# A change to a kernel

A Trainium2 kernel in raw Bass. Each change is traced through the code before it is run; then its result is given, and at the end why.

## The inputs

From the reference program:

~~~python
D_MODEL = 1024
BATCH = 1
SEQ = 256
DEPTH = 1
CHUNK = 64
MIX_W = D_MODEL
POOL_W = MIX_W // 2
CONV_W = MIX_W - POOL_W
POOL_WINDOWS = (2, 4, 8, 16)
N_POOL_GROUPS = len(POOL_WINDOWS)
POOL_GROUP_W = POOL_W // N_POOL_GROUPS
N_CONV_GROUPS = 4
CONV_K = 3
IN_PROJ_W = POOL_W + 3 * CONV_W
MEM_LEN = 256
N_XHEADS = 4
XHEAD_DIM = D_MODEL // N_XHEADS
N_EXPERTS = 32
TOP_K = 4
D_FF = D_MODEL
SWIGLU_LIMIT = 7.0
SWIGLU_ALPHA = 1.702
EXPERT_BLOCK = 256
RMS_EPS = 1e-5
kernel_name = "hybrid_pool_conv_xattn_moe_encoder"
_drawn_inputs = setup_inputs
def setup_inputs(seed: int = 0) -> dict:
    key = jax.random.key(seed)
    ks = jax.random.split(key, 24)
    f32 = jnp.float32
    nrm = lambda k, shape, scale: jax.random.normal(k, shape, f32) * scale
    gain = lambda k, shape: 1.0 + 0.05 * jax.random.normal(k, shape, f32)
    L = DEPTH
    return {
        "x": jax.random.normal(ks[0], (BATCH, SEQ, D_MODEL), f32),
        "mem": jax.random.normal(ks[1], (BATCH, MEM_LEN, D_MODEL), f32),
        "g_mix": gain(ks[2], (L, D_MODEL)),
        "w_in": nrm(ks[3], (L, D_MODEL, IN_PROJ_W), D_MODEL ** -0.5),
        "w_pool": nrm(ks[4], (L, N_POOL_GROUPS, POOL_GROUP_W, POOL_GROUP_W), POOL_GROUP_W ** -0.5),
        "pool_scale": 1.0 + 0.1 * jax.random.normal(ks[5], (L, POOL_W), f32),
        "conv_w": nrm(ks[6], (L, CONV_K, CONV_W), CONV_K ** -0.5),
        "w_out": nrm(ks[7], (L, MIX_W, D_MODEL), MIX_W ** -0.5),
        "g_xattn": gain(ks[8], (L, D_MODEL)),
        "g_mem": gain(ks[9], (L, D_MODEL)),
        "w_q": nrm(ks[10], (L, D_MODEL, D_MODEL), D_MODEL ** -0.5),
        "w_k": nrm(ks[11], (L, D_MODEL, D_MODEL), D_MODEL ** -0.5),
        "w_v": nrm(ks[12], (L, D_MODEL, D_MODEL), D_MODEL ** -0.5),
        "w_o": nrm(ks[13], (L, D_MODEL, D_MODEL), D_MODEL ** -0.5),
        "g_moe": gain(ks[14], (L, D_MODEL)),
        "w_router": nrm(ks[15], (L, D_MODEL, N_EXPERTS), D_MODEL ** -0.5),
        "b_router": nrm(ks[16], (L, N_EXPERTS), 0.01),
        "w_gate_up": nrm(ks[17], (L, N_EXPERTS, D_MODEL, 2 * D_FF), D_MODEL ** -0.5),
        "b_gate_up": nrm(ks[18], (L, N_EXPERTS, 2 * D_FF), 0.01),
        "w_down": nrm(ks[19], (L, N_EXPERTS, D_FF, D_MODEL), D_FF ** -0.5),
        "b_down": nrm(ks[20], (L, N_EXPERTS, D_MODEL), 0.01),
        "g_final": gain(ks[21], (D_MODEL,)),
    }
def setup_inputs(seed=0):
    import zlib
    import numpy as np
    out = dict(_drawn_inputs(seed))
    spreads = {}
    factors = {'g_xattn': 3.219,
     'g_mem': 4.112,
     'b_gate_up': 35.745,
     'b_down': 40.721,
     'g_moe': 2.812,
     'b_router': 7.214}
    for name, (base, spread) in spreads.items():
        noise = np.random.default_rng([zlib.crc32(name.encode()), seed]).standard_normal(out[name].shape)
        drawn = base * np.exp(spread * noise) if base else spread * noise
        out[name] = __import__('jax').numpy.asarray(drawn.astype(out[name].dtype))
    for name, factor in factors.items():
        out[name] = (out[name] * factor).astype(out[name].dtype)
    return out
~~~

## The kernel

This version passes the check below. Parts that the changes do not touch are left out, as marked.

~~~python
from contextlib import ExitStack
import numpy as np
import concourse.bass as bass
from concourse import mybir
F32 = mybir.dt.float32
F32R = mybir.dt.float32r
I32 = mybir.dt.int32
BF16 = mybir.dt.bfloat16
ALU = mybir.AluOpType
ACT = mybir.ActivationFunctionType
AX = mybir.AxisListType
P = 128
D = 1024
KC = D // P
SEQ = 256
TC = SEQ // P
HALF = 512
GROUPS = 4
WINDOWS = (2, 4, 8, 16)
PAD = max(WINDOWS)
CONV_K = 3
HEADS = 4
HEAD_DIM = D // HEADS
E = 32
PARTS = 3
TOP_K = 4
CAP = 64
ROUNDS = SEQ // CAP
LIMIT = 7.0
ALPHA = 1.702
EPS = 1e-5
FAR = 1e30
KB = 256
FRONT_RING = 8
CHUNK = 2048
BIG = 2 * CHUNK
GATE_UP, DOWN = 4, 2
PER_EXPERT = GATE_UP + DOWN
# ... lines 39 to 46 stand in the diff
N_ROWS = 40
A_BANK = dict(u0=0, u1=1, C0=2, v0=3, d0=0, C1=4, v1=5, pool0=1, d1=0, B0=2, pool1=3, B1=0, k0=1, k1=0, k2=2, k3=3,
              q0=4, q1=5, s0=0, q2=1, s1=2, q3=3, s2=4, s3=5, o0=0, o1=1, o2=0, o3=1, logits=0)
A_USES = list(A_BANK)
FIRST_AFTER_ROWS = {"C0": 0, "v0": 1, "C1": 2, "v1": 3, "k2": 0, "k3": 1, "q0": 2, "q1": 3}
T_USES = [["mem0", "x0", "x2", "scale", "h0", "h2", "P0", "P2", "g0", "g2"],
          ["vecm", "mem1", "vec", "x1", "x3", "h1", "h3", "P1", "P3", "g1", "g3"], ["mem2"], ["mem3"]]
HI_ORDER = [f"{name}{i}" for name in ("mem", "x", "h", "o") for i in range(4)]
def a_uses(bank, upto):
    return sum(A_BANK[n] == bank for n in A_USES[:A_USES.index(upto) + 1])
def t_use(name):
    b = [name in uses for uses in T_USES].index(True)
    return b, T_USES[b].index(name) + 1
def program(nc, x, mem, g_mix, w_in, w_pool, pool_scale, conv_w, w_out, g_xattn, g_mem, w_q, w_k,
            w_v, w_o, g_moe, w_router, b_router, w_gate_up, b_gate_up, w_down, b_down, g_final, out):
    with ExitStack() as ctx:
        def sb(name, shape, dt=F32):
            return ctx.enter_context(nc.sbuf_tensor(name, shape, dt))
        def sem(name):
            return ctx.enter_context(nc.semaphore(name))
        base = (nc.sbuf_base + 63) // 64 * 64
        sb("arena", [P, 214 * KB])
# ... lines 69 to 75 stand in the diff
        mix_hi, mix_lo = at("mix_hi", 80, [P, KC, SEQ], F32R), at("mix_lo", 88, [P, KC, SEQ], F32R)
        qT, probs = at("qT", 80, [P, KC, SEQ]), at("probs", 88, [P, TC, HEADS, SEQ])
        hn_hi, hn_lo = at("hn_hi", 96, [P, KC, SEQ], F32R), at("hn_lo", 104, [P, KC, SEQ], F32R)
        gT = at("gT", 96, [P, KC, SEQ])
        v_rows = at("v_rows", 112, [P, TC, D])
        z_pad = at("z_pad", 120, [P, 2, 2 + SEQ])
        zc = at("zc", 120, [P, GROUPS, SEQ], skip=520)
        mem_scale = at("mem_scale", 120, [P, SEQ], skip=520 + GROUPS * SEQ)
        probsT = at("probsT", 120, [P, HEADS, TC, SEQ])
        band = at("band", 128, [P, GROUPS, SEQ + P])
        wp_sb = at("wp_sb", 134, [P, GROUPS, P])
        kT = at("kT", 128, [P, KC, SEQ])
        mem_rows = at("mem_rows", 136, [P, TC, D])
        u_rows, dT = at("u_rows", 136, [P, 2, TC, SEQ]), at("dT", 140, [P, GROUPS, SEQ])
        h_rows, n_rows = at("h_rows", 144, [P, TC, D]), at("n_rows", 152, [P, TC, D])
        acc, out_rows = n_rows, h_rows
        c_buf = at("c_buf", 152, [P, 2, SEQ])
        bias_part = [at(f"bias_part{i}", 154 + 1.5 * i, [P, 3 * D // 4], BF16) for i in range(PARTS)]
        w_hi = [at(f"w_hi{i}", 160 + 4 * i, [P, CHUNK // 2], F32R) for i in range(HI_BUFS)]
        w_lo = [at(f"w_lo{i}", 176 + 4 * i, [P, CHUNK // 2], F32R) for i in range(LO_BUFS)]
        xg_sb = y_sb = at("xg_sb", 160, [P, HALF])
        xT = [at(f"xT{i}", 162 + 2 * i, [P, HALF]) for i in range(2)]
        g_sb = at("g_sb", 166, [P, SEQ])
        glu = act = at("glu", 167, [P, HALF])
        lin = at("lin", 169, [P, HALF])
        sig = actT = at("sig", 171, [P, HALF])
# ... lines 102 to 108 stand in the diff
        sel_rstd = sb("sel_rstd", [P, TC, CAP])
        expert_id = sb("expert_id", [PARTS * E, E + 2], BF16)
        ones = sb("ones", [P, P])
        slot_no = sb("slot_no", [P, CAP])
        frame_no = sb("frame_no", [P, PAD])
        vec_rows = sb("vec_rows", [N_ROWS, P])
        mem_gain_rows = sb("mem_gain_rows", [KC, P])
        vec = sb("vec", [P, N_ROWS + KC])
        gain_moe = sb("gain_moe", [P, KC])
        wr_sb = sb("wr_sb", [P, KC, E])
        br_sb = sb("br_sb", [P, E])
        stat = sb("stat", [P, 5, 4, TC])
        eps = sb("eps", [P, 1])
        warm = sb("warm", [P, 1])
        smax = sb("smax", [P, 4, HEADS, TC])
        qscale = sb("qscale", [P, 2, TC])
        lg = sb("lg", [P, TC, E + 8])
        top = sb("top", [P, TC, 8])
        marked = sb("marked", [P, TC, E + 8])
        mask = sb("mask", [P, TC, E])
        ex = sb("ex", [P, TC, E])
        small = sb("small", [P, 3, TC])
        gate = sb("gate", [P, TC, E + 1])
        place = sb("place", [P, TC, E + 1])
        cnt_i = sb("cnt_i", [1, E], I32)
        most_f = sb("most_f", [1, 1])
        most_i = sb("most_i", [1, 1], I32)
        ps = ctx.enter_context(nc.psum_tensor("ps", [P, 8, HALF], F32))
        bank_row = (2, 3, 4, 5)
        bank_t = (6, 7, 0, 1)
        bank_xg, bank_y = 2, 3
        slot_full = [sem(f"slot_full{i}") for i in range(FRONT_RING)]
        big_full = [sem(f"big_full{i}") for i in range(RING)]
        gain_in = sem("gain_in")
        x_in = [sem("x_in0"), sem("x_in1")]
        mem_in = [sem("mem_in0"), sem("mem_in1")]
        mem_gain_in, first_half_in, sel_rstd_ok = sem("mem_gain_in"), sem("first_half_in"), sem("sel_rstd_ok")
        vec_in, wp_in, wr_in, br_in, raw_in, bias_in, gfin_in = (
            sem(n) for n in ("vec_in", "wp_in", "wr_in", "br_in", "raw_in", "bias_in", "gfin_in"))
        w_hi_ok, w_lo_ok = sem("w_hi_ok"), sem("w_lo_ok")
        halves_used = sem("halves_used")
        chunks_used = sem("chunks_used")
        mem_rstd_ok, diag_ok = sem("mem_rstd_ok"), sem("diag_ok")
        hi_ok = sem("hi_ok")
        cleared, consts, counts_ok, banded = sem("cleared"), sem("consts"), sem("counts_ok"), sem("banded")
        bias_split = sem("bias_split")
        a_full, a_free = sem("a_full"), [sem(f"a_free{i}") for i in range(6)]
        t_full, t_free = ([sem(f"{n}{i}") for i in range(4)] for n in ("t_full", "t_free"))
        lg_full = sem("lg_full")
        row_full, row_free = sem("row_full"), sem("row_free")
        squares, root, scaled = sem("squares"), sem("root"), sem("scaled")
        mixed = sem("mixed")
        z_used = sem("z_used")
        h_added = sem("h_added")
        neg_max, exps, probs_ok = sem("neg_max"), sem("exps"), sem("probs_ok")
        route_neg, route_exp, masked = sem("route_neg"), sem("route_exp"), sem("masked")
        wr_gained = sem("wr_gained")
        qscale_ok = sem("qscale_ok")
        warmed = sem("warmed")
        ranked, counted, routed = sem("ranked"), sem("counted"), sem("routed")
        link = sem("link")
        step_link = sem("step_link")
        onehot_ok, sel_ok, selg_ok = sem("onehot_ok"), sem("sel_ok"), sem("selg_ok")
        xg_full, xg_ok, xT_full, xT_ok = sem("xg_full"), sem("xg_ok"), sem("xT_full"), sem("xT_ok")
        gT_full, g_ok = sem("gT_full"), sem("g_ok")
        glu_ok, sig_ok, act_ok = sem("glu_ok"), sem("sig_ok"), sem("act_ok")
        aT_full, aT_ok, y_ok = sem("aT_full"), sem("aT_ok"), sem("y_ok")
        sc_full, sc_added = sem("sc_full"), sem("sc_added")
        end_squares, end_link, stored = sem("end_squares"), sem("end_link"), sem("stored")
        end_root, end_out = sem("end_root"), sem("end_out")
        MIXED_FOR = (2, 2, 5, 5, 3, 3, 6, 6)
        block = ctx.enter_context(nc.Block())
        def columns(w, c):
            return w[0].rearrange("(k p) n -> p k n", p=P)[:, :, 256 * c:256 * (c + 1)]
        def rows(w, c):
            return w[0, 256 * c:256 * (c + 1), :].rearrange("(a p) n -> p a n", p=P)
        front = [("w_v", rows(w_v, c)) for c in range(4)]
        front += [("w_in", columns(w_in, b)) for b in W_IN_ORDER]
        front += [("w_out", rows(w_out, c)) for c in range(4)]
        front += [("w_k", columns(w_k, c)) for c in range(4)]
        front += [("w_q", columns(w_q, c)) for c in range(4)]
        front += [("w_o", rows(w_o, c)) for c in range(4)]
        first = {name: [n for n, _ in front].index(name) for name in ("w_in", "w_k", "w_out", "w_v", "w_q", "w_o")}
        u_chunks = (first["w_in"], first["w_in"] + 1)
        assert len(front) == FRONT
        def half_of(q, j):
            c = ring[:, q % FRONT_RING, :]
            if q in u_chunks:
                return c.rearrange("p (k n) -> p k n", k=KC)[:, 4 * j:4 * (j + 1), :]
            if front[q][0] in ("w_in", "w_k", "w_q"):
# ... lines 199 to 206 stand in the diff
        def a_complete(eng, name):
            if name in chunk_of:
                eng.wait_ge(halves_used, 2 * (chunk_of[name] + 1))
            else:
                eng.wait_ge(a_full, others.index(name) + 1)
            return ps[:, A_BANK[name], :], a_free[A_BANK[name]]
        def a_evicted(eng, name):
            eng.wait_ge(a_free[A_BANK[name]], a_uses(A_BANK[name], name))
        def row_complete(eng, use, i):
            if i < 3:
                eng.wait_ge(row_full, 3 * ("w_v", "w_out", "w_o").index(use) + i + 1)
# ... lines 218 to 231 stand in the diff
        def more_rounds(eng, most, body):
            k_reg = eng.alloc_register(f"rounds_{eng.engine.name}")
            eng.reg_mov(k_reg, 0)
            with eng.If(most > CAP):
                for b in range(1, ROUNDS):
                    with eng.Fori(0, E) as e:
                        with eng.If(eng.value_load(cnt_i[0:1, bass.ds(e, 1)], min_val=0, max_val=SEQ) > CAP * b):
                            k = eng.snap(k_reg, min_val=0, max_val=SEQ * TOP_K // CAP)
                            body(b, e, k)
                            eng.reg_add(k_reg, k_reg, 1)
# ... lines 242 to 247 stand in the diff
                if q == 2:
                    for c in range(TC):
                        sp.dma_start(h_rows[:, c, :], x[0, P * c:P * (c + 1), :]).then_inc(x_in[c], 16)
                if q == FRONT_RING:
                    sp.wait_ge(banded, GROUPS)
                    sp.dma_start(wp_sb[:], w_pool[0].rearrange("g c d -> c g d")).then_inc(wp_in, 16)
                    sp.dma_start(wr_sb[:], w_router[0].rearrange("(k p) e -> p k e", p=P)).then_inc(wr_in, 16)
                    sp.dma_start(br_sb[:], b_router[0].partition_broadcast(P)).then_inc(br_in, 16)
# ... lines 256 to 262 stand in the diff
                    sp.wait_ge(bias_split, 2 * PARTS - 1)
                    for i in range(PARTS):
                        part = bias[E * i:E * (i + 1), :]
                        sp.dma_start(part[:, 0:2 * D].rearrange("e (q n) -> e q n", q=4), bias_part[i][:, 0:HALF]) \
                            .then_inc(bias_in, 16)
                        sp.dma_start(part[:, 2 * D:].rearrange("e (q n) -> e q n", q=4), bias_part[i][:, HALF:]) \
                            .then_inc(bias_in, 16)
                dst = ring[:, q % FRONT_RING, :].rearrange("p (k n) -> p k n", k=src.shape[1])
                if q == 0:
# ... lines 272 to 279 stand in the diff
                elif slot == 4:
                    a_complete(sp, "k3")
                elif slot == 8:
                    a_complete(sp, "s3")
                elif slot == 5:
                    b, uses = t_use("P3")
                    sp.wait_ge(t_full[b], uses)
                elif slot == 7:
                    a_complete(sp, "o3")
                elif slot == 9:
# ... lines 290 to 307 stand in the diff
                    part = slice(half * HALF, (half + 1) * HALF)
                    sp.wait_ge(end_out, 2 * c + half + 1)
                    sp.dma_start(out[0, P * c:P * (c + 1), part], out_rows[:, c, part]).then_inc(stored, 16)
            sp.wait_ge(stored, 16 * TC * 2)
        @block.gpsimd
        def _(pool):
            pool.memset(ident[:], 0.0).then_inc(cleared, 1)
            pool.memset(tri[:], 1.0).then_inc(cleared, 1)
            pool.wait_ge(cleared, 2)
            pool.affine_select(out=ident[:], in_=ident[:], compare_op=ALU.not_equal, fill=1.0, base=0,
                               pattern=[[-1, P]], channel_multiplier=1).then_inc(consts, 1)
            pool.affine_select(out=tri[:], in_=tri[:], compare_op=ALU.is_gt, fill=0.0, base=0,
                               pattern=[[1, P]], channel_multiplier=-1).then_inc(consts, 1)
            pool.memset(ones[:], 1.0).then_inc(consts, 1)
            pool.memset(eps[:], EPS).then_inc(consts, 1)
            pool.iota(frame_no[:], pattern=[[1, PAD]], base=1, channel_multiplier=0,
                      allow_small_or_imprecise_dtypes=True).then_inc(consts, 1)
            pool.memset(expert_id[:, E:E + 2], 0.0).then_inc(consts, 1)
            pool.wait_ge(consts, 6)
            for i in range(PARTS):
                pool.tensor_copy(expert_id[E * i:E * (i + 1), 0:E], ident[E * i:E * (i + 1), E * i:E * (i + 1)]).then_inc(consts, 1)
                pool.wait_ge(consts, 6 + i + 1)
            pool.memset(z_pad[:, :, 0:2], 0.0).then_inc(consts, 1)
            pool.iota(slot_no[:], pattern=[[1, CAP]], base=1, channel_multiplier=0,
                      allow_small_or_imprecise_dtypes=True).then_inc(consts, 1)
            pool.memset(gate[:, :, E:E + 1], 0.0).then_inc(consts, 1)
            pool.memset(place[:, :, E:E + 1], 0.0).then_inc(consts, 1)
            pool.memset(lg[:, :, E:E + 8], -FAR).then_inc(consts, 1)
            steps = [0]
            def step(ins):
                steps[0] += 1
                ins.then_inc(cleared, 1)
                pool.wait_ge(cleared, 2 + steps[0])
            for g, w in enumerate(WINDOWS):
                inside, later = band[:, g, 0:SEQ], band[:, g, SEQ:SEQ + P]
                step(pool.memset(later, 1.0 / w))
                step(pool.memset(band[:, g, PAD:SEQ], 1.0 / w))
                pool.wait_ge(counts_ok, g + 1)
                for part, n in ((later, P), (inside, SEQ)):
                    step(pool.affine_select(out=part, in_=part, compare_op=ALU.is_ge, fill=0.0, base=0,
                                            pattern=[[1, n]], channel_multiplier=-1))
                    step(pool.affine_select(out=part, in_=part, compare_op=ALU.is_ge, fill=0.0, base=w - 1,
                                            pattern=[[-1, n]], channel_multiplier=1))
                step(pool.tensor_tensor(later, later, ident[:], ALU.subtract))
                pool.tensor_tensor(inside[:, 0:P], inside[:, 0:P], ident[:], ALU.subtract).then_inc(banded, 1)
            b, n = t_use("x3")
            pool.wait_ge(t_full[b], n)
            pool.wait_ge(raw_in, 32)
            for i in range(PARTS):
                if i:
                    pool.tensor_tensor(bias_raw[:], bias_raw[:], bias_part[i - 1][:], ALU.subtract).then_inc(bias_split, 1)
                    pool.wait_ge(bias_split, 2 * i)
                pool.tensor_copy(bias_part[i][:], bias_raw[:]).then_inc(bias_split, 1)
                pool.wait_ge(bias_split, 2 * i + 1)
        N_CONSTS = 11 + PARTS
        @block.tensor
        def _(pe):
            def t_begin(name):
                b, n = t_use(name)
                if n > 1:
                    pe.wait_ge(t_free[b], n - 1)
                return ps[:, bank_t[b], :], t_full[b]
            def transpose_rows(name, src, pair):
                bank, done = t_begin(f"{name}{pair}")
                for c in range(2):
                    for t in range(TC):
                        k = 2 * pair + c
                        mm = pe.transpose(bank[:, c * SEQ + t * P:c * SEQ + (t + 1) * P],
                                          src[:, t, k * P:(k + 1) * P], ident[:])
                mm.then_inc(done, 1)
            def keep_clock(n):
                for _ in range(n):
                    pe.matmul(ps[:, bank_row[3], 0:P], ident[:], ident[:], start=True, stop=True)
            def a_begin(name):
                bank = A_BANK[name]
                before = a_uses(bank, name) - 1
                if before:
                    pe.wait_ge(a_free[bank], before)
                if name in FIRST_AFTER_ROWS:
                    pe.wait_ge(row_free if name[0] in "Cv" else h_added, FIRST_AFTER_ROWS[name] + 1)
# ... lines 388 to 390 left out
            def column_half(bank, j, src_hi, src_lo):
                hi, lo = (w[:].rearrange("p (k n) -> p k n", k=KC) for w in split_half(j))
                pe.wait_ge(w_hi_ok, j + 1)
                for n, (w, src) in enumerate(((hi, src_hi), (hi, src_lo), (lo, src_hi))):
# ... lines 395 to 405 left out
            def project_u(i):
                bank = a_begin(f"u{i}")
                for f in range(2):
# ... lines 409 to 411 left out
                    for n, (w, src) in enumerate(((hi, hn_hi), (hi, hn_lo), (lo, hn_hi))):
# ... lines 413 to 431 left out
            def project_rows(use, k, src_hi, src_lo, last_use=None):
# ... lines 433 to 437 left out
                if k == KC - 1:
                    order.sort(key=lambda step: R_ORDER[use].index(step[1]))
# ... lines 440 to 459 left out
            for pair in range(4):
                transpose_rows("mem", mem_rows, pair)
            for k in range(KC):
# ... lines 463 to 469 left out
                if k in (4, 6):
                    pe.wait_ge(scaled, 1)
                    for pair in (k - 4, k - 3):
                        transpose_rows("x", n_rows, pair)
# ... lines 474 to 603 left out
                pe.wait_ge(xg_ok, s + 1)
                for j in range(4):
                    mm = pe.transpose(ps[:, bank_t[0], j * P:(j + 1) * P], xg_sb[:].rearrange("s (p a) -> s a p", a=4)[:, j, :], ident[:])
                mm.then_inc(xT_full, 1)
            def gate_up(s, par, wait_chunk, ahead=1, between=None):
                pe.wait_ge(onehot_ok, s + ahead)
                for bank in range(2):
                    for half in range(2):
                        pe.matmul(ps[CAP * half:CAP * (half + 1), bank, :], onehot[par][:],
                                  bias[:, bank * D + half * HALF:bank * D + (half + 1) * HALF], start=True, stop=False,
                                  skip_group_check=True)
                pe.wait_ge(xT_ok, s + ahead)
                for c in range(GATE_UP):
                    w = wait_chunk(c)
                    for a in range(2):
                        j = 2 * (c % 2) + a
                        lhsT = xT[par][:, j * P + CAP * (c // 2):j * P + CAP * (c // 2 + 1)]
                        for bank in range(2):
                            for half in range(2):
                                mm = pe.matmul(ps[CAP * half:CAP * (half + 1), bank, :], lhsT,
                                               w[:, a * CHUNK + bank * D + half * HALF:a * CHUNK + bank * D + (half + 1) * HALF],
                                               start=False, stop=(c == GATE_UP - 1 and a == 1), skip_group_check=True)
                    mm.then_inc(chunks_used, 1)
                    if c == 0 and between is not None:
                        between()
            def turn_gates(s, par, ahead=1):
                pe.wait_ge(selg_ok, s + ahead)
                for t in range(TC):
                    mm = pe.transpose(ps[:, bank_t[1], t * P:(t + 1) * P],
                                      selg[par][:, t, :, :].rearrange("p d s -> p (d s)"), ident[:])
                mm.then_inc(gT_full, 1)
            def turn_act(s):
                pe.wait_ge(act_ok, s + 1)
                pe.wait_ge(g_ok, s + 1)
                for j in range(4):
                    mm = pe.transpose(ps[:, bank_t[1], j * P:(j + 1) * P], act[:].rearrange("s (p r) -> s r p", r=4)[:, j, :], ident[:])
                mm.then_inc(aT_full, 1)
            def bias_down(par):
                for half in range(2):
                    pe.matmul(ps[CAP * half:CAP * (half + 1), bank_y, :], onehot[par][:],
                              bias[:, 2 * D + half * HALF:2 * D + (half + 1) * HALF], start=True, stop=False,
                              skip_group_check=True)
            def down(s, wait_chunk):
                pe.wait_ge(aT_ok, s + 1)
                for h in range(DOWN):
                    w = wait_chunk(GATE_UP + h)
                    for r in range(4):
                        lhsT = actT[:, r * P + CAP * h:r * P + CAP * (h + 1)]
                        for half in range(2):
                            mm = pe.matmul(ps[CAP * half:CAP * (half + 1), bank_y, :], lhsT,
                                           w[:, r * D + half * HALF:r * D + (half + 1) * HALF], start=False,
                                           stop=(h == DOWN - 1 and r == 3), skip_group_check=True)
                    mm.then_inc(chunks_used, 1)
            def scatter(s):
                pe.wait_ge(y_ok, s + 1)
                for t in range(TC):
                    for half in range(2):
                        rws = slice(CAP * half, CAP * (half + 1))
                        mm = pe.matmul(ps[:, (4 if t == 0 else 2) + half, :], g_sb[rws, t * P:(t + 1) * P],
                                       y_sb[rws, :], start=True, stop=True, skip_group_check=True)
                    mm.then_inc(sc_full, 1)
            gather(0)
            keep_clock(4)
            turn_tokens(0)
            pe.wait_ge(bias_in, 16 * 2 * PARTS)
            most = load_most(pe)
            for s in range(E):
                def ring_chunk(c, s=s):
                    return expert_chunk(pe, s * PER_EXPERT + c)
                def scatter_last(s=s):
                    if s > 0:
                        scatter(s - 1)
                gate_up(s, s % 2, ring_chunk, between=scatter_last)
                gather(s + 1)
                turn_gates(s, s % 2)
                bias_down(s % 2)
                turn_act(s)
                turn_tokens(s + 1)
                down(s, ring_chunk)
            scatter(E - 1)
# ... lines 684 to 691 stand in the diff
                turn_gates(s, 0, ahead=2)
                bias_down(0)
                turn_act(s)
                down(s, ring_chunk)
                scatter(s)
            more_rounds(pe, most, again)
        @block.scalar
        def _(act_e):
            def copy(dst, src, done):
                act_e.activation(dst, src, ACT.Copy).then_inc(done, 1)
            def fetch_table(fn):
                fetched[0] += 1
                act_e.activation(warm[:], ones[:, 0:1], fn).then_inc(warmed, 1)
                act_e.wait_ge(warmed, fetched[0])
            fetched = [0]
            def square(n, c, src, junk, done):
                act_e.activation(junk[:, c, :], src[:, c, :], ACT.Square, scale=D ** -0.5,
                                 accum_out=stat[:, n - 1, 0, c:c + 1]).then_inc(done, 1)
            def root_of(n):
                act_e.wait_ge(squares, TC * n)
                act_e.activation(stat[:, n - 1, 1, :], stat[:, n - 1, 0, :], ACT.Sqrt, bias=eps[:]).then_inc(root, 1)
            def t_out(name, fn):
                b, n = t_use(name)
                act_e.wait_ge(t_full[b], n)
                fn(ps[:, bank_t[b], :], t_free[b])
            def with_gain(dst, row, pair):
                def fn(bank, done):
                    for c in range(2):
                        k = 2 * pair + c
                        ins = act_e.activation(dst[:, k, :], bank[:, c * SEQ:(c + 1) * SEQ], ACT.Copy,
                                               scale=vec[:, row + k:row + k + 1])
                    ins.then_inc(done, 1)
                return fn
            def a_out(name, dst):
                bank, done = a_complete(act_e, name)
                copy(dst, bank.rearrange("p (a b) -> p a b", a=2), done)
            def hi(*halves):
                for j in halves:
                    if j == 0:
                        act_e.wait_ge(first_half_in, 16)
                    elif j == 1 or j % 2 == 0:
                        act_e.wait_ge(slot_full[j // 2 % FRONT_RING], 16 * (j // 2 // FRONT_RING + 1))
                    if j >= HI_BUFS:
                        act_e.wait_ge(halves_used, j - HI_BUFS + 1)
                    src = half_of(j // 2, j % 2)
                    copy(w_hi[j % HI_BUFS][:].rearrange("p (k n) -> p k n", k=src.shape[1]), src, w_hi_ok)
            def hi_tiles(name, pair, dst, row):
                t_out(f"{name}{pair}", lambda bank, done: with_gain(dst, row, pair)(bank, hi_ok))
            rows_of = [(ROW_MIX, g_mix[0].rearrange("(c p) -> c p", p=P)),
                       (ROW_XATTN, g_xattn[0].rearrange("(c p) -> c p", p=P)),
                       (ROW_MOE, g_moe[0].rearrange("(c p) -> c p", p=P)),
                       (ROW_POOL, pool_scale[0].rearrange("(c p) -> c p", p=P)),
                       (ROW_CONV, conv_w[0].rearrange("k (c p) -> (k c) p", p=P))]
            act_e.dma_start(mem_gain_rows[:], g_mem[0].rearrange("(c p) -> c p", p=P)).then_inc(mem_gain_in, 16)
            for r, src in rows_of:
                act_e.dma_start(vec_rows[r:r + src.shape[0], :], src).then_inc(vec_in, 16)
            act_e.wait_ge(consts, 4)
            fetch_table(ACT.Sqrt)
            t_out("vecm", lambda bank, done: copy(vec[:, ROW_MEM:ROW_MEM + KC], bank[:, 0:KC], done))
            act_e.wait_ge(t_free[1], 1)
            hi_tiles("mem", 0, mn_hi, ROW_MEM), hi_tiles("mem", 1, mn_hi, ROW_MEM)
            hi(0)
            hi_tiles("mem", 2, mn_hi, ROW_MEM), hi_tiles("mem", 3, mn_hi, ROW_MEM)
            hi(1, 2, 3)
            t_out("vec", lambda bank, done: copy(vec[:, 0:N_ROWS], bank[:, 0:N_ROWS], done))
            act_e.wait_ge(t_free[1], t_use("vec")[1])
            for c in range(TC):
                act_e.wait_ge(x_in[c], 16)
                square(1, c, h_rows, squares_out, squares)
            root_of(1)
            hi(4, 5)
            for c in range(TC):
                act_e.wait_ge(mem_in[c], 16)
                square(2, c, mem_rows, squares_out, squares)
            root_of(2)
            hi(6, 7, 8)
            hi_tiles("x", 0, hn_hi, ROW_MIX), hi_tiles("x", 1, hn_hi, ROW_MIX)
            hi(9, 10)
            hi_tiles("x", 2, hn_hi, ROW_MIX), hi_tiles("x", 3, hn_hi, ROW_MIX)
            hi(11)
# ... lines 772 to 799 left out
            def softmax(h):
# ... lines 801 to 803 left out
                for t in range(TC):
                    ins = act_e.activation(probs[:, t, h, :], ps[:, A_BANK[f"s{h}"], t * SEQ:(t + 1) * SEQ], ACT.Exp,
                                           bias=smax[:, 1, h, t:t + 1], scale=qscale[:, 0, t:t + 1],
# ... lines 807 to 830 left out
            act_e.wait_ge(bias_in, 16 * 2 * PARTS)
# ... lines 832 to 839 left out
            for t in range(TC):
                act_e.activation(ex[:, t, :], lg[:, t, 0:E], ACT.Exp, bias=small[:, 0, t:t + 1]).then_inc(route_exp, 1)
# ... lines 842 to 853 left out
            def y_out(s):
                act_e.wait_ge(chunks_used, s * PER_EXPERT + PER_EXPERT)
# ... lines 856 to 874 left out
            for c in range(TC):
# ... lines 876 to 878 left out
                act_e.activation(stat[:, 4, 1, c:c + 1], stat[:, 4, 0, c:c + 1], ACT.Sqrt, bias=eps[:]).then_inc(end_root, 1)
        @block.vector
        def _(dve):
# ... lines 882 to 901 left out
            def t_with_gain(name, dst, row, pair):
                b, n = t_use(f"{name}{pair}")
                dve.wait_ge(t_full[b], n)
                gain = vec[:, row + 2 * pair:row + 2 * pair + 2].unsqueeze(2).broadcast_to([P, 2, SEQ])
                dve.tensor_tensor(dst[:, 2 * pair:2 * pair + 2, :],
                                  ps[:, bank_t[b], :].rearrange("p (c t) -> p c t", c=2), gain,
                                  ALU.mult).then_inc(t_free[b], 1)
            def lo_tiles(name, pair, dst_hi, dst, row):
                b, _ = t_use(f"{name}{pair}")
                dve.wait_ge(hi_ok, HI_ORDER.index(f"{name}{pair}") + 1)
                for c in range(2):
                    k = 2 * pair + c
# ... lines 914 to 928 left out
            for g, w in enumerate(WINDOWS):
# ... lines 930 to 1008 left out
            dve.wait_ge(bias_split, 2 * PARTS - 1)
# ... lines 1010 to 1054 left out
            def out_head(h):
                bank, done = a_complete(dve, f"o{h}")
                dve.wait_ge(hi_ok, HI_ORDER.index(f"o{h}") + 1)
# ... lines 1058 to 1113 left out
            def select(s, e, par, shift=0):
                at = place[:, :, bass.ds(e, 1)].broadcast_to([P, TC, CAP])
                slots = slot_no[:].unsqueeze(1).broadcast_to([P, TC, CAP])
                if shift:
                    dve.scalar_tensor_tensor(out=sel[:], in0=at, scalar=float(shift), in1=slots, op0=ALU.subtract,
                                             op1=ALU.is_equal).then_inc(sel_ok, 1)
                else:
                    dve.tensor_tensor(sel[:], slots, at, ALU.is_equal).then_inc(sel_ok, 1)
                dve.tensor_copy(onehot[par][:], expert_id[:, bass.ds(e, 1)].broadcast_to([PARTS * E, CAP])).then_inc(onehot_ok, 1)
# ... lines 1123 to 1138 left out
            def activate(s):
                dve.wait_ge(chunks_used, s * PER_EXPERT + GATE_UP)
# ... lines 1141 to 1193 left out
            dve.wait_ge(gfin_in, 16)
            dve.wait_ge(sc_added, k * TC + E * TC)
            for c in range(TC):
# ... lines 1197 to 1199 left out
                for half in range(2):
                    part = slice(half * HALF, (half + 1) * HALF)
                    dve.scalar_tensor_tensor(out=out_rows[:, c, part], in0=acc[:, c, part],
                                             scalar=stat[:, 4, 2, c:c + 1], in1=gfin[:, part], op0=ALU.mult,
                                             op1=ALU.mult).then_inc(end_out, 1)
_INS = ["x", "mem", "g_mix", "w_in", "w_pool", "pool_scale", "conv_w", "w_out", "g_xattn", "g_mem", "w_q", "w_k", "w_v",
        "w_o", "g_moe", "w_router", "b_router", "w_gate_up", "b_gate_up", "w_down", "b_down", "g_final"]
def kernel(**inputs):
# ... lines 1208 to 1211 left out
    for name in _INS:
        a = np.ascontiguousarray(inputs[name])
        arrays[f"in_{name}"] = a
        args.append(nc.dram_tensor(f"in_{name}", a.shape, mybir.dt.from_np(a.dtype), kind="ExternalInput").ap())
    out = nc.dram_tensor("out_h", (1, SEQ, D), F32, kind="ExternalOutput").ap()
# ... lines 1217 to 1219 left out
~~~

## The check

Each version is built for the chip and then run in the instruction-level simulator with its race detector on. The run must end, and the outputs must be finite and agree with the reference within bounds. A version can fail by a data race, a semaphore race, a deadlock, NaN or inf, wrong values, a read of memory that it has not written, or a refusal by the build. The simulator fills memory that was never written with NaN and refuses most reads of bytes that still belong to an earlier tile.

## Change 1, to the kernel above

~~~diff
--- before.py
+++ after.py
@@ -39,8 +39,32 @@
 TOTAL = E * PER_EXPERT
 W_IN_ORDER = (0, 1, 4, 6, 5, 7, 2, 3)
 FRONT = 7 * 4
-SLOT_ORDER = (10, 4, 2, 3, 8, 5, 0, 7, 1, 9, 6)
-RING = len(SLOT_ORDER)
+LOAD_ORDER = (10, 4, 2, 3, 8, 5, 0, 7, 1, 9, 6)
+UNIT_SLOTS = (2, 3, 0, 1, 4, 5, 6, 7, 9, 10, 8)
+RING = len(UNIT_SLOTS)
+PAIRED_FROM, PAIRED_TO = 4 * RING, TOTAL - PER_EXPERT
+PAIRS = RING // 2
+def ring_plan():
+    last, count, transfers, slot_of, full = {}, [0] * RING, [], [], []
+    n = pair = 0
+    while n < TOTAL:
+        if n < PAIRED_FROM:
+            into = [UNIT_SLOTS[n % RING]]
+        else:
+            into = list(UNIT_SLOTS[2 * (pair % PAIRS):2 * (pair % PAIRS) + 2])
+            pair += 1
+        wide = PAIRED_FROM <= n < PAIRED_TO and (False or n % PER_EXPERT < GATE_UP)
+        for group in ([into] if wide else [[i] for i in into]):
+            first_used = max(last.get(i, -1) for i in group) + 1
+            count[group[0]] += 1
+            transfers.append((n, group, first_used))
+            for i in group:
+                last[i] = n
+                slot_of.append(i)
+                full.append((group[0], count[group[0]]))
+                n += 1
+    return transfers, slot_of, full, count
+TRANSFERS, SLOT_OF, FULL, SLOT_COUNT = ring_plan()
 HI_BUFS, LO_BUFS = 4, 4
 R_ORDER = {"w_v": (0, 1, 2, 3), "w_out": (0, 1, 2, 3), "w_o": (0, 2, 1, 3)}
 ROW_MIX, ROW_XATTN, ROW_MOE, ROW_POOL, ROW_CONV, ROW_MEM = 0, 8, 16, 24, 28, 40
@@ -69,7 +93,8 @@
         def at(name, kb, shape, dt=F32, skip=0):
             return nc.alloc_sbuf_tensor_at(name, shape, dt, offset=base + 4 * (int(kb * KB) + skip))
         ring = at("ring", 0, [P, FRONT_RING, CHUNK])
-        slots = [at(f"slot{i}", kb, [P, BIG]) for i, kb in enumerate((0, 16, 32, 48, 64, 80, 96, 112, 128, 176, 198))]
+        slots = [at(f"slot{i}", kb, [P, BIG]) for i, kb in enumerate((0, 16, 32, 48, 64, 80, 96, 112, 128, 176, 192))]
+        pair_slots = {i: at(f"pair{i}", kb, [P, 2 * BIG]) for i, kb in ((0, 0), (2, 32), (4, 64), (6, 96), (9, 176))}
         mn_hi, mn_lo = at("mn_hi", 64, [P, KC, SEQ], F32R), at("mn_lo", 72, [P, KC, SEQ], F32R)
         squares_out = at("squares_out", 88, [P, TC, D])
         bias_raw = at("bias_raw", 80, [P, 3 * D // 4])
@@ -102,7 +127,7 @@
         sel = at("sel", 173, [P, TC, CAP])
         selg = [at(f"selg{i}", 173.5 + i, [P, TC, 2, CAP]) for i in range(2)]
         onehot = [at(f"onehot{i}", 175.5 + 0.125 * i, [PARTS * E, CAP], BF16) for i in range(2)]
-        bias = at("bias", 192, [PARTS * E, 3 * D], BF16)
+        bias = at("bias", 208, [PARTS * E, 3 * D], BF16)
         h_squares = at("h_squares", 0, [P, TC, D])
         ident = sb("ident", [P, P])
         tri = sb("tri", [P, P])
@@ -199,8 +224,9 @@
                 return c.rearrange("p (k n) -> p k n", k=KC)[:, :, j * P:(j + 1) * P]
             return c.rearrange("p (a n) -> p a n", a=2)[:, j:j + 1, :]
         def expert_chunk(eng, n):
-            eng.wait_ge(big_full[n % RING], 16 * (n // RING + 1))
-            return slots[SLOT_ORDER[n % RING]][:]
+            slot, count = FULL[n]
+            eng.wait_ge(big_full[slot], 16 * count)
+            return slots[SLOT_OF[n]][:]
         others = [n for n in A_USES if n[0] not in "uCvBkql"]
         chunk_of = {n: first["w_in"] + i for i, n in enumerate(("u0", "u1", "C0", "v0", "C1", "v1", "B0", "B1"))}
         chunk_of.update({f"{m}{h}": [q for q in range(FRONT) if front[q][0] == f"w_{m}"][h] for m in "kq" for h in range(4)})
@@ -218,14 +244,14 @@
             else:
                 eng.wait_ge(halves_used, 2 * (first[use] + 4))
             return R_ORDER[use][i]
-        def expert_source(e, c):
+        def expert_source(e, c, wide=1):
             if c < GATE_UP:
                 rows_of = w_gate_up[0, bass.ds(e, 1), HALF * (c // 2):HALF * (c // 2 + 1), :].rearrange("o (p a) n -> p (o a) n", a=4)
-                return rows_of[:, 2 * (c % 2):2 * (c % 2 + 1), :].rearrange("p a n -> p (a n)")
+                return rows_of[:, 2 * (c % 2):2 * (c % 2 + wide), :].rearrange("p a n -> p (a n)")
             half = w_down[0, bass.ds(e, 1), HALF * (c - GATE_UP):HALF * (c - GATE_UP + 1), :]
             return half.rearrange("o (p r) n -> p (o r n)", r=4)
-        GFIN_AFTER = max(n for n in range(TOTAL) if n % RING == RING - 2)
-        gfin = at("gfin", {9: 176}[SLOT_ORDER[RING - 2]], [P, D])
+        gfin = at("gfin", 128, [P, D])
+        assert UNIT_SLOTS[-1] == 8
         def load_most(eng):
             eng.wait_ge(routed, 1)
             return eng.value_load(most_i[0:1, 0:1], min_val=0, max_val=SEQ)
@@ -242,6 +268,8 @@
             return eng.snap(k_reg, min_val=0, max_val=SEQ * TOP_K // CAP)
         @block.sync
         def _(sp):
+            def load_unit(n):
+                sp.dma_start(slots[SLOT_OF[n]][:], expert_source(n // PER_EXPERT, n % PER_EXPERT)).then_inc(big_full[SLOT_OF[n]], 16)
             for c in range(TC):
                 sp.dma_start(mem_rows[:, c, :], mem[0, P * c:P * (c + 1), :]).then_inc(mem_in[c], 16)
             for q, (_, src) in enumerate(front):
@@ -256,7 +284,7 @@
                     sp.dma_start(gain_moe[:].rearrange("p (c a) -> p c a", c=2), g_moe[0].rearrange("(c p a) -> p c a", c=2, a=4)).then_inc(gain_in, 16)
                     sp.dma_start(bias_raw[:, 0:HALF], b_gate_up[0].rearrange("e (q n) -> (e q) n", q=4)).then_inc(raw_in, 16)
                     sp.dma_start(bias_raw[:, HALF:], b_down[0].rearrange("e (q n) -> (e q) n", q=4)).then_inc(raw_in, 16)
-                    sp.dma_start(slots[SLOT_ORDER[0]][:], expert_source(0, 0)).then_inc(big_full[0], 16)
+                    load_unit(UNIT_SLOTS.index(LOAD_ORDER[0]))
                 if q >= FRONT_RING:
                     sp.wait_ge(w_lo_ok, 2 * (q - FRONT_RING + 1))
                 if q == first["w_q"]:
@@ -272,8 +300,7 @@
                     sp.dma_start(dst[:, 0:1, :], src[:, 0:1, :]).then_inc(first_half_in, 16)
                     dst, src = dst[:, 1:2, :], src[:, 1:2, :]
                 sp.dma_start(dst, src).then_inc(slot_full[q % FRONT_RING], 16)
-            for n in range(1, RING):
-                slot = SLOT_ORDER[n]
+            for slot in LOAD_ORDER[1:]:
                 if slot < 4:
                     last = max(q for q in range(FRONT) if q % FRONT_RING == 2 * slot + 1)
                     sp.wait_ge(w_lo_ok, 2 * (last + 1))
@@ -290,18 +317,22 @@
                     sp.wait_ge(halves_used, 2 * FRONT)
                 elif slot == 6:
                     sp.wait_ge(lg_full, TC)
-                sp.dma_start(slots[slot][:], expert_source(n // PER_EXPERT, n % PER_EXPERT)).then_inc(big_full[n], 16)
+                load_unit(UNIT_SLOTS.index(slot))
             most = load_most(sp)
-            for n in range(RING, TOTAL):
-                sp.wait_ge(chunks_used, n - RING + 1)
-                sp.dma_start(slots[SLOT_ORDER[n % RING]][:], expert_source(n // PER_EXPERT, n % PER_EXPERT)) \
-                    .then_inc(big_full[n % RING], 16)
-            sp.wait_ge(chunks_used, GFIN_AFTER + 1)
-            sp.dma_start(gfin[:], g_final.partition_broadcast(P)).then_inc(gfin_in, 16)
+            for n, into, used_up in TRANSFERS:
+                if n >= RING:
+                    sp.wait_ge(chunks_used, used_up)
+                    if len(into) == 1:
+                        load_unit(n)
+                    else:
+                        sp.dma_start(pair_slots[into[0]][:], expert_source(n // PER_EXPERT, n % PER_EXPERT, wide=2)) \
+                            .then_inc(big_full[into[0]], 16)
+                if n == TOTAL - 1:
+                    sp.dma_start(gfin[:], g_final.partition_broadcast(P)).then_inc(gfin_in, 16)
             def load_again(b, e, k):
                 sp.wait_ge(chunks_used, k * PER_EXPERT + TOTAL)
                 for c in range(PER_EXPERT):
-                    sp.dma_start(slots[SLOT_ORDER[c]][:], expert_source(e, c)).then_inc(big_full[c], 16)
+                    sp.dma_start(slots[UNIT_SLOTS[c]][:], expert_source(e, c)).then_inc(big_full[UNIT_SLOTS[c]], 16)
             more_rounds(sp, most, load_again)
             for c in range(TC):
                 for half in range(2):
@@ -684,8 +715,8 @@
             def again(b, e, k):
                 s = k + E
                 def ring_chunk(c):
-                    pe.wait_ge(big_full[c], k * 16 + 16 * (len(range(c, TOTAL, RING)) + 1))
-                    return slots[SLOT_ORDER[c]][:]
+                    pe.wait_ge(big_full[UNIT_SLOTS[c]], k * 16 + 16 * (SLOT_COUNT[UNIT_SLOTS[c]] + 1))
+                    return slots[UNIT_SLOTS[c]][:]
                 gather(s + 1)
                 turn_tokens(s + 1)
                 gate_up(s, 0, ring_chunk, ahead=2)
~~~

### Trace

1. Hunks in order.
 - Constants: `SLOT_ORDER` is replaced by `LOAD_ORDER`, `UNIT_SLOTS` and `ring_plan()`, which yields `TRANSFERS`, `SLOT_OF`, `FULL` and `SLOT_COUNT`.
 - Memory: slot 10 moves from 198 to 192. `pair_slots` are new aliases at 0, 32, 64, 96 and 176, each `2 * BIG`. `bias` moves from 192 to 208.
 - `expert_chunk`: the `big_full` index becomes a slot number, with its count taken from `FULL`.
 - `expert_source` gains `wide`. `gfin` moves from 176 to 128 (slot 8), and `GFIN_AFTER` goes.
 - Sync: `load_unit` is added, the early load and first fill use it, and the main loop walks `TRANSFERS` with wide loads. `load_again` is re-indexed.
 - Tensor engine: `ring_chunk` in `again` is re-indexed.

2. Plan, first trips. TOTAL = 192, RING = 11, PAIRED_FROM = 44, PAIRED_TO = 186, PAIRS = 5. For n = 0..43, `into` is one slot and `wide` is False. n = 0 goes to slot 2, n = 1 to 3, n = 2 to 0, n = 8 to 9, n = 9 to 10, n = 10 to 8. At n = 11 slot 2 returns with `first_used` 1. Each slot reaches count 4 by n = 43, whose slot is 8.

3. Plan from 44 on. n = 44: pair (2,3), 44 % 6 = 2, so wide. The last uses are 33 and 34, so the wait is 35. n = 46: slots (0,1), c = 4, two single transfers with waits 36 and 37. n = 48: (4,5), c = 0, wide, wait 39. n = 50: (6,7), c = 2, wide, wait 41. n = 52: (9,10), c = 4, singles, waits 42 and 43. n = 54: (2,3), c = 0, wide, wait 46. n stays even, so a wide load begins only at c = 0 or 2 and never crosses an expert. 44 + 2 * 74 = 192, so the loop ends exactly. From 186 on all loads are single.

4. Are the pair aliases contiguous over their slots? Slots are 4096 * 4 bytes = 16 KiB. Pair 2 spans 32..64 = slots 2 and 3; pair 0 spans 0..32; pair 4 spans 64..96; pair 6 spans 96..128; pair 9 spans 176..208 = slot 9 (176..192) and slot 10 (192..208). The keys 0, 2, 4, 6, 9 match every possible `into[0]`. No `KeyError` and no gap.

5. Space. Slot 10 formerly ended at 198 + 16 = 214, the arena's size in KiB. Now `bias` is 3 * 1024 * 2 bytes = 6 KiB per partition at 208, ending at 214. The end is unchanged and slot 10 ends at 208 where `bias` starts. Does the early load of slot 10 hit older data in 192..198? The `w_lo` buffers end at 176 + 12 + 4 = 192. The other printed `at` buffers outside slots lie below 192 too. The region had only `bias`, so the early load is free. `bias` at 208..214 is touched by nothing but its own DMAs.

6. Contents of a wide load. With `wide=2` and c % 2 = 0 the slice is `0:4`, which flattens to 4 * 2048 = 8192 elements and matches `[P, 2 * BIG]`. The second 4096 are a = 2, 3, which is what the unit load for odd c takes with `2:4`. The row half is `c // 2`, equal for c and c + 1. At `wide=1` the slice is `2*(c%2):2*(c%2+1)`, as before. Both operands are DRAM and SBUF on the sync queue with equal dtypes and the partition in dim 0, so the DMA is legal.

7. First fill. Each slot keeps its own precondition branch, since the loop still branches on `slot`. Only the chunk number differs: slot 10 takes n = 9, slot 4 takes n = 4, slot 2 takes n = 0. `load_unit(UNIT_SLOTS.index(slot))` gives `SLOT_OF[n] == slot`. Each fill increments `big_full[slot]` once, and `FULL[n]` is (slot, 1) for n < 11. All eleven fills still precede `load_most(sp)`, and their order over slots is the old one, so no new wait cycle arises. The body of the slot 9 branch is unchanged, and so are the slot's address and its place in the order.

8. Can a reload overwrite a slot still being read? `chunks_used` is incremented by the last matmul of each chunk, and matmuls complete in order. A single transfer waits for `last[i] + 1`, a wide one for the larger of both. Middle trip: pair (2,3) holds 54 and 55 wide. n = 64 (c = 4) goes singly to slot 2 on wait 55 and n = 65 to slot 3 on wait 56. n = 74 (c = 2) is wide and waits 66. Chunk 55 is in slot 3 alone, so the load of 64 into slot 2 does not touch it.

9. Semaphore counts in that trip. Chunks 54 and 55 both wait on `big_full[2]` at the same 16 * count. After chunk 54 is used, transfer 64 may raise `big_full[2]` before chunk 55's wait is executed. Can that wait be met by the wrong increments? The tensor engine already passed the same threshold for chunk 54, and transfer 64 is issued only once `chunks_used` reaches 55, which follows that wait. The two DMAs' increments are therefore ordered, and chunk 55's wait depends on the first DMA, already complete. The Trainium skill's DMA page warns about two in-flight DMAs sharing a semaphore; here the first has fully landed before the second is issued. For the second slot of a pair, `big_full[3]` moves only on single loads, and `count[group[0]]` counts only those.

10. Does every wait have progress? Each `used_up` is at most n: 35 for 44, 46 for 54, and 182 for 191, where slots (6,7) last held 180 and 181. The chunks it asks for were loaded by earlier transfers, so the sync queue never waits on a chunk it has yet to load.

11. `gfin` at 128 occupies 128..132 inside slot 8, whose last chunk is 43. The DMA is issued after the wait for n = 191, well above 44. Later pairs never name slot 8, since PAIRS = 5 covers only the first ten entries, and the assert holds. `h_rows` starts at 144, clear of it. `kT` and `band` are front-phase data in this region and were already overwritten by slot 8's first load under its unchanged precondition. The vector engine still waits `gfin_in` 16.

12. Extra rounds. `load_again` writes slots 2, 3, 0, 1, 4, 5 after `chunks_used` reaches TOTAL + 6k and increments `big_full[UNIT_SLOTS[c]]`. The reader expects 16 * (SLOT_COUNT + 1 + k) on the same semaphore. The counts are right, including slot 3 with its fewer increments. `gfin` in slot 8 is not overwritten. With k = 0 the last use of each slot precedes chunk 192.

13. Names. The printed uses of `SLOT_ORDER` and `GFIN_AFTER` are all replaced. `FULL`, `SLOT_OF`, `SLOT_COUNT` and `TRANSFERS` are module globals defined before use, after `TOTAL` and `PER_EXPERT`.

14. Weighing. No printed line leads to a fault. The riskiest access is the single reload of slot 2 sharing `big_full[2]` with a wide pair whose second half is unread. It is closed by `first_used = max(last.get(i, -1) for i in group) + 1` together with the in-order waits of `expert_chunk`. A strict race checker objecting to that repeated wait is the remaining doubt. The forecast is a pass.

Verdict before the run: it passes the check (chance of passing: 88 in 100).

### Result

The version read memory that it had not written, or went out of bounds.

~~~text
RuntimeError: Attempt to read data for sbuf tensor slot2_52 (id: 10) accessed memory that's potentially conflicting with
  - pair2_62 (line 94, 
~~~

## Trying a fix

The message refuses a read through `slot2_52` (id 10) because its bytes may conflict with `pair2_62`. Line 94 belongs to the latter: it is the `return nc.alloc_sbuf_tensor_at` in `at`; the rest is cut. Transfer 44 is the first wide one and writes chunks 44 and 45 through `pair_slots[2]`, at 32 to 64 KiB. `expert_chunk` then returns `slots[SLOT_OF[44]]`, a separate tensor at 32 to 48. Addresses and order agree, but the bytes belong to the pair tensor. The added `pair_slots` line set this off. All five pairs share the slip. Reader and writer need one tensor. Choosing a name only in `expert_chunk` would leave single loads changing the owner; making the ten slots views of the pairs covers both sides. Slot 8 has no pair.

~~~diff
--- before.py
+++ after.py
@@ -94,6 +94,8 @@
             return nc.alloc_sbuf_tensor_at(name, shape, dt, offset=base + 4 * (int(kb * KB) + skip))
         ring = at("ring", 0, [P, FRONT_RING, CHUNK])
-        slots = [at(f"slot{i}", kb, [P, BIG]) for i, kb in enumerate((0, 16, 32, 48, 64, 80, 96, 112, 128, 176, 192))]
         pair_slots = {i: at(f"pair{i}", kb, [P, 2 * BIG]) for i, kb in ((0, 0), (2, 32), (4, 64), (6, 96), (9, 176))}
+        slots = {8: at("slot8", 128, [P, BIG])}
+        for i, pair in pair_slots.items():
+            slots[i], slots[i + 1] = pair[:, 0:BIG], pair[:, BIG:2 * BIG]
         mn_hi, mn_lo = at("mn_hi", 64, [P, KC, SEQ], F32R), at("mn_lo", 72, [P, KC, SEQ], F32R)
         squares_out = at("squares_out", 88, [P, TC, D])
~~~

Wide loads, single loads and matmuls now name the same tensor for each pair, so a read finds its own bytes. Addresses, waits, counts and the 214 KiB total stay. The new risk is a half of a pair written in the first fill while front data lives under the other half; `ring` already coexists with slots in that way. Chunk 55's repeated wait is ordered safely. A pass is likely. Chance of passing: 87 in 100.

The patched version passed the check.

The pass confirms that the refusal was about the tensor's name. The patch only quiets the check: each load and each matmul uses the same bytes, waits and counts as before, and a chip run was not made. It gives up no overlap and keeps the wide loads. `expert_chunk`, returning a `pair_slots` half for wide chunks, is another place to mend, which no run tested.

## Why change 1 failed

The rule that decides the case comes from the stated check: for most reads, bytes have to be read through the tensor that last wrote them, or a view of it, whatever other tensor has the same address. Before the change, the printed expert loads and `expert_chunk` both went through the tensors of `slots`, picked by `SLOT_ORDER`, so writer and reader had one name.

On a chip the operand is only an address; both names give 32 KiB-based bytes, and `big_full` orders write before read. By the code only the checker objects; a chip run is not run.

The trace in hindsight. Step 4 is true in what it states but stopped short. It asked only "Are the pair aliases contiguous over their slots?" and closed on addresses, as if equal bytes made equal tensors. The printed check says that the simulator "refuses most reads of bytes that still belong to an earlier tile". Following chunk 44 from `pair_slots[into[0]][:]` to `return slots[SLOT_OF[n]][:]` would have shown the change of name.

Step 6 checked size and content of the wide load, again not its reader's name. The false step behind the verdict is 14: "No printed line leads to a fault" does not hold, since the wide `dma_start` and the `return` are both printed. It chose the sharing of `big_full[2]` as the riskiest access and did not weigh the wide load's new destination tensor.

Step 9 holds: the increments of transfer 64 come after those that chunk 55's wait counts, so they are safe. The patched version keeps that wait and passed. The counts and waits of steps 3 and 10 hold too. The last sentence of step 5 is false as written, though the refusal does not rest on it: in the printed lines only its DMAs write `bias`, but the matmuls of `gate_up` and `bias_down` read it.

To carry over. When a change adds an overlapping `alloc_sbuf_tensor_at` alias, for writing or for reading, follow each write to its reader and compare tensor names as well as addresses: this simulator refuses most reads through one tensor of bytes last written through another.
